# Two transformer layers with three attention branches and a convolution-gated feed-forward block

A Trainium2 kernel in raw Bass, and a series of changes to it. Each change is traced through the code, then its result is given.

For each of two layers the kernel normalises `x`, projects values, runs sixteen head pairs through three differently masked attention branches, projects the mix back into `x`, and applies a convolution-gated feed-forward block in four quarters. The sync engine streams weight pieces into a ring of four slots; the scalar engine makes the high part of each piece, the vector engine makes the low part, and the tensor engine forms three products per piece into two accumulator banks. The scalar engine also does the exponentials and PSUM copies, the vector engine the masks, reciprocals and residual adds, and gpsimd the later squares of `x`, the powers and most low parts of the activations. Every engine runs its own instruction stream, and counting semaphores, some of them seeded by `dve.sem_inc`, order all accesses across engines.

## The inputs

The reference program's inputs, by name, type and shape:

~~~text
x: float32 [1, 256, 2048]
ln_attn: float32 [2, 2048]
w_in: float32 [2, 2048, 5120]
sink_b: float32 [2, 10]
rpb_c: float32 [2, 10, 15, 31]
mix_gain: float32 [2, 2048]
w_out: float32 [2, 2048, 2048]
ln_ffn: float32 [2, 2048]
w_up: float32 [2, 2048, 11264]
conv_w: float32 [2, 3, 11264]
conv_b: float32 [2, 11264]
w_down: float32 [2, 5632, 2048]
ln_final: float32 [2048]
~~~

## The kernel

This version passes the check below. Parts that the changes do not touch are left out, as marked.

~~~python
from contextlib import ExitStack
import numpy as np
import concourse.bass as bass
from concourse import mybir
P = 128
F32 = mybir.dt.float32
F32R = mybir.dt.float32r
ALU = mybir.AluOpType
ACT = mybir.ActivationFunctionType
AX = mybir.AxisListType
DEPTH, D, T, HD, D_FF = 2, 2048, 256, 64, 5632
HA, HB, HC, HKV = 12, 10, 10, 2
WA, WB, WKV, WC = HA * HD, HB * HD, HKV * HD, HC * HD
VCOLS = WA + WKV + WC
EPS = 1e-6
NEG = -1e30
KC = D // P
TT = T // P
NVB = VCOLS // 512
FC = D_FF // P
QUARTERS = 4
FQ = FC // QUARTERS
PA, PB, PC = HA // 2, HB // 2, HC // 2
PAIRS = PA + PB + PC
ROT = 2 * PA + 1 + PB
BRANCHES = ((0, WA), (WA, WB), (WA + WB, WC))
RING = 4
PIECE = 8 * P
PIECE_DOWN = FQ * P
G_V, G_PROJ, G_OUT, G_FFN = 0, 2 * NVB, 2 * NVB + 14, 2 * NVB + 14 + KC // 2
G_UP, G_DOWN = FQ, KC // 4
G_QUARTER = G_UP + G_DOWN
GROUPS = G_FFN + QUARTERS * G_QUARTER
MAIN = G_FFN
R_V, R_PROJ, R_MIX, R_OUT = 0, NVB, NVB + 14, NVB + 14 + KC // 2
R_FFN = R_OUT + KC // 2
R_QUARTER = FQ + KC // 2
ROUNDS = R_FFN + QUARTERS * R_QUARTER
O_LN1, O_MIX, O_LN2, O_CONV, O_SINK = 0, KC, 2 * KC, 3 * KC, 3 * KC + 8 * FC
NPAR = O_SINK + HB
O_COS, O_SIN, O_ROT, O_ID, O_ONE = 0, T, 2 * T, 2 * T + P, 2 * T + 2 * P
O_MASK = 2 * T + 3 * P
NCONST = O_MASK + 3 * TT * T
SEED_SLOT = RING
SEED_ACC = 1
SEED_SCORES = 1
SEED_HEAD = 2
SEED_PAIR = 1
SEED_ROT = 2
SEED_ROT_READ = 1
SEED_PROD = 1
SEED_SQ = 1
def build(nc, xT, w_main, w_up, w_down, bias_c, params, consts, outT):
    with ExitStack() as ctx:
        def sb(name, shape, dt=F32):
            return ctx.enter_context(nc.sbuf_tensor(name, shape, dt))
        def bank(name):
            return ctx.enter_context(nc.psum_tensor(name, [P, 512], F32))
        def sem(name):
            return ctx.enter_context(nc.semaphore(name))
# ... lines 61 to 73 left out
        with nc.sbuf_tensor("bias", [P, HC, TT * T], F32) as bias:
            pass
        act_hi, act_lo = sb("act_hi", [P, FQ, T], F32R), sb("act_lo", [P, FQ, T], F32R)
        par = sb("par", [P, DEPTH * NPAR + KC])
        con = sb("con", [P, NCONST])
        raw = [sb("raw0", [P, T]), sb("raw1", [P, T])]
        q_sb, k_sb = sb("q_sb", [P, T]), sb("k_sb", [P, T])
        rot_sin, rot_cos = sb("rot_sin", [P, T]), sb("rot_cos", [P, T])
        with nc.sbuf_tensor("s_sb", [P, 2, TT * T], F32) as s_sb:
            pass
        gate, value = sb("gate", [P, T]), sb("value", [P, T])
        silu, prod = sb("silu", [P, T]), sb("prod", [P, T])
        pt_sb = sb("pt_sb", [P, 2, TT * T])
        junk = sb("junk", [P, WA])
        mx, nmx = sb("mx", [P, 4]), sb("nmx", [P, 4])
        den, esink, den_all, rden = (sb(n, [P, 4]) for n in ("den", "esink", "den_all", "rden"))
        branch_ssq, branch_ms, branch_r = (sb(n, [P, 3, TT]) for n in ("branch_ssq", "branch_ms", "branch_r"))
        sq, sq_sum = sb("sq", [P, T]), sb("sq_sum", [P, T])
        ms, r_tok = sb("ms", [P, TT]), sb("r_tok", [P, TT])
        silu_first = sb("silu_first", [P, TT])
        minus_half, zeros = sb("minus_half", [P, TT]), sb("zeros", [P, T])
        diag = sb("diag", [P, TT, P])
        cos, sin = con[:, O_COS:O_COS + T], con[:, O_SIN:O_SIN + T]
        rot_m, ident, ones = (con[:, o:o + P] for o in (O_ROT, O_ID, O_ONE))
        mask_a, mask_b, mask_c = (con[:, O_MASK + b * TT * T:O_MASK + (b + 1) * TT * T] for b in range(3))
        landed = [sem(f"landed{s}") for s in range(RING)]
        x_landed, par_landed, id_landed, con_landed, mask_landed, bias_landed, stored = (
            sem(n) for n in ("x_landed", "par_landed", "id_landed", "con_landed", "mask_landed", "bias_landed",
                             "stored"))
        slot_used, v_tile0, rot_ready, scores_ready, transposed, pv_done, ssq_ready, r_ready, mixt_ready = (
            sem(n) for n in ("slot_used", "v_tile0", "rot_ready", "scores_ready", "transposed", "pv_done",
                             "ssq_ready", "r_ready", "mixt_ready"))
        hi_done, exp_done, pt_ready, h_hi_done, branch_sq, mix_hi_done, affine_done, silu_done, act_hi_done = (
            sem(n) for n in ("hi_done", "exp_done", "pt_ready", "h_hi_done", "branch_sq", "mix_hi_done",
                             "affine_done", "silu_done", "act_hi_done"))
        split_done, rot_read, rot_done, masked, maxed, den_done, recip_done, mixed_done = (
            sem(n) for n in ("split_done", "rot_read", "rot_done", "masked", "maxed", "den_done", "recip_done",
                             "mixed_done"))
        ms_done, diag_done, h_done, branch_ms_done, branch_scaled, tap_done = (
            sem(n) for n in ("ms_done", "diag_done", "h_done", "branch_ms_done", "branch_scaled", "tap_done"))
        cos_done, bias_ready, sq_done, sum_done, r_tok_done, branch_r_done, h_lo_done, prod_done, act_lo_done = (
            sem(n) for n in ("cos_done", "bias_ready", "sq_done", "sum_done", "r_tok_done", "branch_r_done",
                             "h_lo_done", "prod_done", "act_lo_done"))
        half_set, zeros_set, mask_begun = sem("half_set"), sem("zeros_set"), sem("mask_begun")
        acc_free = [sem("acc_free0"), sem("acc_free1")]
        def par_col(l, col):
            return par[:, bass.ds(l * NPAR + col, 1)]
        block = ctx.enter_context(nc.Block())
        @block.sync
        def _(sp):
            sp.dma_start(x[:], xT).then_inc(x_landed, 16)
            sp.dma_start(par[:], params).then_inc(par_landed, 16)
            sp.dma_start(con[:, O_ID:O_MASK], consts[:, O_ID:O_MASK]).then_inc(id_landed, 16)
            def load(g, s, src, cols):
                sp.wait_ge(split_done, RING * g + s + 1)
                sp.dma_start(w_raw[:, s, 0:cols], src).then_inc(landed[s], 16)
            with sp.Fori(0, DEPTH) as l:
                with sp.Fori(0, MAIN) as i:
                    for s in range(RING):
                        load(l * GROUPS + i, s, w_main[bass.ds(l * MAIN + i, 1), s].rearrange("a p c -> (a p) c"), PIECE)
                with sp.Fori(0, QUARTERS) as q:
                    with sp.Fori(0, G_UP) as i:
                        for s in range(RING):
                            load(l * GROUPS + q * G_QUARTER + i + G_FFN, s,
                                 w_up[bass.ds(l * FC + q * FQ + i, 1), s].rearrange("a p c -> (a p) c"), PIECE)
                    with sp.Fori(0, G_DOWN) as i:
                        for s in range(RING):
                            load(l * GROUPS + q * G_QUARTER + i + (G_FFN + G_UP), s,
                                 w_down[bass.ds(l * (QUARTERS * G_DOWN) + q * G_DOWN + i, 1), s].rearrange("a p c -> (a p) c"),
                                 PIECE_DOWN)
            for c in range(0, KC, 4):
                sp.wait_ge(h_done, DEPTH * 2 * KC + c + 4)
                sp.dma_start(outT[:, c:c + 4], h_full[:, c:c + 4]).then_inc(stored, 16)
            sp.wait_ge(stored, 16 * KC // 4)
        @block.tensor
        def _(pe):
            def mm3(out, hi, lo, start, stop, stationary_hi, stationary_lo):
                pe.matmul(out, stationary_hi, hi, start=start, stop=False)
                pe.matmul(out, stationary_hi, lo, start=False, stop=False)
                return pe.matmul(out, stationary_lo, hi, start=False, stop=stop)
            def piece_split(g, s):
                pe.wait_ge(split_done, RING * g + s + (SEED_SLOT + 1))
            def acc_taken(l, rnd, b):
                pe.wait_ge(acc_free[b], l * ROUNDS + rnd + SEED_ACC)
            def chunk(l, g, s0, rnd, b, k_ready=None):
                acc_taken(l, rnd, b)
                for k in range(KC):
                    s, kk = s0 + k // 8, k % 8
                    if kk == 0:
                        piece_split(g, s)
                    if k_ready:
                        k_ready(k)
                    w = slice(kk * P, (kk + 1) * P)
                    last = mm3(acc[b][:, 0:T], h_hi[:, k], h_lo[:, k], k == 0, k == KC - 1, w_hi[s][:, w], w_lo[s][:, w])
                    if kk == 7:
                        last.then_inc(slot_used, 1)
            def norm(n):
                for t in range(TT):
                    last = pe.matmul(aux[:, T + t:T + t + 1], sq_sum[:, t * P:(t + 1) * P], ones[:, 0:1],
                                     start=True, stop=True)
                last.then_inc(ssq_ready, 1)
                for t in range(TT):
                    pe.wait_ge(diag_done, 2 * n + t + 1)
                    last = pe.matmul(aux[:, t * P:(t + 1) * P], ones, diag[:, t], start=True, stop=True)
                last.then_inc(r_ready, 1)
            def rotate(l, i, b):
                pe.wait_ge(acc_free[b], l * ROUNDS + i + (R_PROJ + SEED_ACC + 1))
                pe.wait_ge(rot_read, l * ROT + 2 * i + (b + SEED_ROT_READ))
                pe.matmul(aux[:, 0:T], rot_m, raw[b][:], start=True, stop=True).then_inc(rot_ready, 1)
            def scores(l, pair):
                for hh in range(2):
                    pe.wait_ge(masked, l * (2 * PAIRS) + 2 * pair + (hh - 1 + SEED_HEAD))
                    rows = slice(hh * HD, (hh + 1) * HD)
                    for t in range(TT):
                        last = pe.matmul(scores_ps[hh][:, t * T:(t + 1) * T], q_sb[rows, t * P:(t + 1) * P],
                                         k_sb[rows, :], start=True, stop=True)
                    last.then_inc(scores_ready, 1)
            def transposes(l, pair):
                for hh in range(2):
                    pe.wait_ge(exp_done, l * (2 * PAIRS) + 2 * pair + (hh + 1))
                    pe.wait_ge(pt_ready, l * (2 * PAIRS) + 2 * pair + (hh - 1 + SEED_HEAD))
                    for kb in range(TT):
                        for t in range(TT):
                            last = pe.transpose(pt_ps[hh][:, kb * T + t * P:kb * T + (t + 1) * P],
                                                s_sb[:, hh, t * T + kb * P:t * T + (kb + 1) * P], ident)
                    last.then_inc(transposed, 1)
            def values(l, pair, vcol):
                pe.wait_ge(mixed_done, l * PAIRS + pair + SEED_PAIR)
                for hh in range(2):
                    pe.wait_ge(pt_ready, l * (2 * PAIRS) + 2 * pair + (hh + 1 + SEED_HEAD))
                    for t in range(TT):
                        for kb in range(TT):
                            last = pe.matmul(o_ps[:, (hh * TT + t) * HD:(hh * TT + t + 1) * HD],
                                             pt_sb[:, hh, kb * T + t * P:kb * T + (t + 1) * P],
                                             v[:, kb, bass.ds(vcol + hh * HD, HD)], start=kb == 0, stop=kb == TT - 1)
                last.then_inc(pv_done, 1)
            def mix_t(l, c):
                acc_taken(l, R_MIX + c // 2, c % 2)
                for t in range(TT):
                    last = pe.transpose(acc[c % 2][:, t * P:(t + 1) * P], mixed[:, t, c * P:(c + 1) * P], ident)
                last.then_inc(mixt_ready, 1)
            pe.wait_ge(id_landed, 16)
            with pe.Fori(0, DEPTH) as l:
                lg = l * GROUPS
                pe.wait_ge(sum_done, l * (5 * (KC + 1)) + (KC + 1))
                norm(2 * l)
                with pe.Fori(0, NVB) as blk:
                    for half in range(2):
                        for s in range(RING):
                            piece_split(lg + 2 * blk + half, s)
                            for t in range(TT):
                                if half == 0 and s == 0:
                                    acc_taken(l, blk, t)
                                for kk in range(2):
                                    k = half * 8 + s * 2 + kk
                                    if t == 0:
                                        pe.wait_ge(h_lo_done, l * (2 * KC) + (k + 1))
                                    cols = slice(kk * 512, (kk + 1) * 512)
                                    tok = slice(t * P, (t + 1) * P)
                                    pe.matmul(acc[t][:], h_hi[:, k, tok], w_hi[s][:, cols], start=k == 0, stop=False)
                                    pe.matmul(acc[t][:], h_hi[:, k, tok], w_lo[s][:, cols], start=False, stop=False)
                                    last = pe.matmul(acc[t][:], h_lo[:, k, tok], w_hi[s][:, cols], start=False,
                                                     stop=k == KC - 1)
                                if k == KC - 1 and t == 0:
                                    last.then_inc(v_tile0, 1)
                            last.then_inc(slot_used, 1)
                pe.wait_ge(con_landed, 16)
                def step_a(i, pairs_before):
                    chunk(l, lg + i + G_PROJ, 0, i + R_PROJ, 0)
                    if pairs_before >= 1:
                        rotate(l, i - 1, 1)
                    if pairs_before >= 2:
                        transposes(l, i - 2)
                    chunk(l, lg + i + G_PROJ, 2, i + R_PROJ, 1)
                    if pairs_before >= 2:
                        values(l, i - 2, (i - 2) * P)
                    if pairs_before >= 1:
                        pe.wait_ge(rot_done, l * ROT + 2 * i + SEED_ROT)
                        scores(l, i - 1)
                    rotate(l, i, 0)
# ... lines 254 to 275 left out
                def step_c(i):
                    pair, at = PA + PB + i, PA + 3 + i
                    chunk(l, lg + G_PROJ + at, 0, R_PROJ + at, 0)
                    transposes(l, pair - 2)
                    if i == 0:
                        pe.wait_ge(rot_done, l * ROT + ROT + SEED_ROT)
                    else:
                        pe.wait_ge(acc_free[0], l * ROUNDS + (R_PROJ + at + SEED_ACC))
                        pe.wait_ge(acc_free[1], l * ROUNDS + (R_PROJ + at + SEED_ACC))
                    scores(l, pair - 1)
                    chunk(l, lg + G_PROJ + at, 2, R_PROJ + at, 1)
                    values(l, pair - 2, WA if i < 2 else WA + WKV + (i - 2) * P)
# ... lines 288 to 307 left out
                def mix_ready(k):
                    pe.wait_ge(acc_free[k % 2], l * ROUNDS + (R_MIX + k // 2 + SEED_ACC + 1))
                chunk(l, lg + G_OUT, 0, R_OUT, 0, mix_ready)
                chunk(l, lg + G_OUT, 2, R_OUT, 1)
                with pe.Fori(1, KC // 2) as i:
                    chunk(l, lg + i + G_OUT, 0, i + R_OUT, 0)
                    chunk(l, lg + i + G_OUT, 2, i + R_OUT, 1)
                pe.wait_ge(sum_done, l * (5 * (KC + 1)) + 2 * (KC + 1))
                norm(2 * l + 1)
                def h_ready(k):
                    pe.wait_ge(h_lo_done, l * (2 * KC) + (KC + k + 1))
                with pe.Fori(0, QUARTERS) as q:
# ... lines 320 to 325 left out
                    def down(i, first):
                        for s in range(RING):
                            acc_taken(l, r0 + 2 * i + (R_FFN + FQ + s // 2), s % 2)
                            piece_split(g0 + i + (G_FFN + G_UP), s)
                            for k in range(FQ):
                                if first and s == 0:
                                    pe.wait_ge(act_lo_done, l * FC + q * FQ + (k + 1 + SEED_PROD))
                                w = slice(k * P, (k + 1) * P)
                                last = mm3(acc[s % 2][:, 0:T], act_hi[:, k], act_lo[:, k], k == 0, k == FQ - 1,
                                           w_hi[s][:, w], w_lo[s][:, w])
                            last.then_inc(slot_used, 1)
                    down(0, True)
                    with pe.Fori(1, G_DOWN) as i:
                        down(i, False)
            pe.wait_ge(sum_done, DEPTH * 5 * (KC + 1) + (KC + 1))
            norm(2 * DEPTH)
        @block.scalar
        def _(act):
            def hi(g, s, cols=PIECE):
                act.wait_ge(landed[s], 16 * g + 16)
                act.wait_ge(slot_used, RING * g + s + 1)
                act.activation(w_hi[s][:, 0:cols], w_raw[:, s, 0:cols], ACT.Copy).then_inc(hi_done, 1)
            def chunk_ready(g, s):
                act.wait_ge(slot_used, RING * g + s + (SEED_SLOT + 1))
            def norm(n):
                for c in range(KC):
                    act.wait_ge(h_done, n * KC + (c + 1))
                    act.activation(h_hi[:, c], h_full[:, c], ACT.Copy).then_inc(h_hi_done, 1)
            def copy_raw(l, i, b, is_q):
                chunk_ready(l * GROUPS + i + G_PROJ, 1 + 2 * b)
                act.wait_ge(rot_done, l * ROT + 2 * i + (b - 1 + SEED_ROT))
                act.activation(raw[b][:], acc[b][:, 0:T], ACT.Copy,
                               scale=HD ** -0.5 if is_q else 1.0).then_inc(acc_free[b], 1)
            def copy_c(l, i, b):
                chunk_ready(l * GROUPS + (G_PROJ + PA + 3 + i), 1 + 2 * b)
                act.wait_ge(scores_ready, l * (2 * PAIRS) + 2 * (PA + PB + i) + SEED_SCORES)
                act.activation((k_sb if b else q_sb)[:], acc[b][:, 0:T], ACT.Copy,
                               scale=1.0 if b else HD ** -0.5).then_inc(acc_free[b], 1)
            def copy_pt(l, pair):
                for hh in range(2):
                    act.wait_ge(transposed, l * (2 * PAIRS) + 2 * pair + (hh + 1 + SEED_HEAD))
                    act.wait_ge(pv_done, l * PAIRS + pair + SEED_PAIR)
                    act.activation(pt_sb[:, hh], pt_ps[hh][:], ACT.Copy).then_inc(pt_ready, 1)
            def exps(l, pair, sink=None):
                act.wait_ge(recip_done, l * PAIRS + pair + SEED_PAIR)
                for hh in range(2):
# ... lines 372 to 375 left out
                    for t in range(TT):
                        at = slice(t * T, (t + 1) * T)
                        last = act.activation(s_sb[:, hh, at], s_sb[:, hh, at], ACT.Exp,
                                              bias=nmx[:, 2 * hh + t:2 * hh + t + 1],
                                              accum_out=den[:, 2 * hh + t:2 * hh + t + 1])
                    last.then_inc(exp_done, 1)
            def branch_squares(l, br):
                o, w = BRANCHES[br]
                last_pair = (PA, PA + PB, PAIRS)[br]
                act.wait_ge(mixed_done, l * PAIRS + (last_pair + SEED_PAIR))
                for t in range(TT):
                    act.wait_ge(branch_sq, 3 * TT * l + (TT * br + t + SEED_SQ))
                    act.activation(junk[:, 0:w], mixed[:, t, o:o + w], ACT.Square,
                                   accum_out=branch_ssq[:, br, t:t + 1]).then_inc(branch_sq, 1)
            def mix_hi(l, c):
                act.wait_ge(mixt_ready, l * KC + (c + 1))
                act.activation(h_hi[:, c], acc[c % 2][:, 0:T], ACT.Copy,
                               scale=par_col(l, O_MIX + c)).then_inc(mix_hi_done, 1)
            act.wait_ge(half_set, 1)
            act.wait_ge(x_landed, 16)
            for t in range(4):
                tok = slice(t * T // 4, (t + 1) * T // 4)
                act.activation(h_full[:, :, tok], x[:, :, tok], ACT.Square).then_inc(sq_done, KC // 4)
            for s in range(RING):
                hi(0, s)
            act.wait_ge(par_landed, 16)
            with act.Fori(0, DEPTH) as l:
                lg = l * GROUPS
                norm(2 * l)
                with act.Fori(0, NVB) as blk:
                    for s in range(RING):
                        hi(lg + 2 * blk + 1, s)
                    for s in range(RING - 1):
                        hi(lg + 2 * blk + 2, s)
                    act.wait_ge(v_tile0, NVB * l + blk + 1)
# ... lines 411 to 413 left out
                def step_a(i, pairs_before):
                    g = lg + i + (G_PROJ + 1)
                    hi(g, 0)
                    hi(g, 1)
                    copy_raw(l, i, 0, True)
                    if pairs_before >= 2:
                        copy_pt(l, i - 2)
                    hi(g, 2)
                    hi(g, 3)
                    copy_raw(l, i, 1, False)
                    if pairs_before >= 1:
                        exps(l, i - 1)
# ... lines 426 to 446 left out
                for i in range(PC):
# ... lines 448 to 453 left out
                    hi(g, 2)
                    exps(l, pair - 1, sink=PB - 1 if i == 0 else None)
                    hi(g, 3)
                    copy_c(l, i, 1)
# ... lines 458 to 462 left out
                exps(l, PAIRS - 1)
                for c in range(PA):
                    mix_hi(l, c)
                copy_pt(l, PAIRS - 1)
                for c in range(PA, PA + PB):
                    mix_hi(l, c)
                branch_squares(l, 2)
                for c in range(PA + PB, KC):
                    mix_hi(l, c)
                act.activation(silu_first[:], minus_half[:], ACT.Silu)
                with act.Fori(0, KC // 2) as i:
                    for s in range(RING):
                        hi(lg + i + (G_OUT + 1), s)
                norm(2 * l + 1)
                with act.Fori(0, QUARTERS) as q:
                    g0 = lg + q * G_QUARTER
                    def up(j, cols):
                        g = g0 + j + (G_FFN + 1)
                        f = q * FQ + j
# ... lines 482 to 485 left out
                        act.activation(gate[:], acc[0][:, 0:T], ACT.Identity,
                                       scale=par[:, bass.ds(col + (O_CONV + 1), 1)],
                                       bias=par[:, bass.ds(col + (O_CONV + 3), 1)]).then_inc(affine_done, 1)
                        hi(g, 2, cols)
                        act.wait_ge(acc_free[0], l * ROUNDS + q * R_QUARTER + j + (R_FFN + SEED_ACC + 1))
                        act.wait_ge(prod_done, l * FC + f + SEED_PROD)
                        act.activation(silu[:], gate[:], ACT.Silu).then_inc(silu_done, 1)
                        hi(g, 3, cols)
                        chunk_ready(g - 1, 3)
                        act.activation(value[:], acc[1][:, 0:T], ACT.Identity,
                                       scale=par[:, bass.ds(col + (O_CONV + 5), 1)],
                                       bias=par[:, bass.ds(col + (O_CONV + 7), 1)]).then_inc(affine_done, 1)
                        act.wait_ge(prod_done, l * FC + f + (SEED_PROD + 1))
                        act.activation(act_hi[:, bass.ds(j, 1)].rearrange("p a t -> p (a t)"), prod[:],
# ... lines 500 to 510 left out
        def _(dve):
            def lo(g, s, cols=PIECE):
                dve.wait_ge(hi_done, RING * g + s + 1)
                dve.tensor_tensor(w_lo[s][:, 0:cols], w_raw[:, s, 0:cols], w_hi[s][:, 0:cols].bitcast(F32),
                                  ALU.subtract).then_inc(split_done, 1)
            def norm(n, gains):
                dve.wait_ge(ssq_ready, n + 1)
                dve.tensor_scalar(ms[:], aux[:, T:T + TT], 1.0 / D, EPS, ALU.mult, ALU.add).then_inc(ms_done, 1)
                dve.wait_ge(r_tok_done, n + 1)
                for t in range(TT):
                    dve.tensor_scalar(diag[:, t], ident, r_tok[:, t:t + 1], None, ALU.mult).then_inc(diag_done, 1)
                dve.wait_ge(r_ready, n + 1)
                for c in range(KC):
                    dve.scalar_tensor_tensor(h_full[:, c], x[:, c], gains(c), aux[:, 0:T], ALU.mult,
                                             ALU.mult).then_inc(h_done, 1)
            def rotated(l, i, b, pair, is_q):
                dve.wait_ge(rot_ready, l * ROT + 2 * i + (b + 1))
                dve.wait_ge(rot_done, l * ROT + 2 * i + (b + SEED_ROT))
                dve.tensor_tensor(rot_sin[:], aux[:, 0:T], sin, ALU.mult).then_inc(rot_read, 1)
                dve.wait_ge(rot_read, l * ROT + 2 * i + (b + SEED_ROT_READ + 1))
                dve.wait_ge(cos_done, l * ROT + 2 * i + (b + 1))
                dve.wait_ge(scores_ready, l * (2 * PAIRS) + 2 * pair + SEED_SCORES)
                dve.tensor_tensor((q_sb if is_q else k_sb)[:], rot_sin[:], rot_cos[:], ALU.add).then_inc(rot_done, 1)
            def mask(l, pair, masks, sink=None):
                for hh in range(2):
                    dve.wait_ge(scores_ready, l * (2 * PAIRS) + 2 * pair + (hh + 1 + SEED_SCORES))
# ... lines 537 to 549 left out
                    last.then_inc(maxed, 1)
            def recip(l, pair, sink=None):
                dve.wait_ge(exp_done, l * (2 * PAIRS) + 2 * pair + 2)
                total = den
                if sink is not None:
                    dve.tensor_tensor(den_all[:], den[:], esink[:], ALU.add).then_inc(den_done, 1)
                    dve.wait_ge(den_done, PB * l + (sink + 1))
                    total = den_all
                dve.wait_ge(mixed_done, l * PAIRS + pair + SEED_PAIR)
                dve.reciprocal(rden[:], total[:]).then_inc(recip_done, 1)
            def outputs(l, pair):
                dve.wait_ge(recip_done, l * PAIRS + pair + (1 + SEED_PAIR))
                dve.wait_ge(pv_done, l * PAIRS + pair + (1 + SEED_PAIR))
                to = mixed[:, :, bass.ds(pair * P, P)].rearrange("p t (h d) -> p h t d", h=2)
                dve.tensor_tensor(to, o_ps[:, 0:2 * TT * HD].rearrange("p (h t d) -> p h t d", h=2, t=TT),
                                  rden[:].rearrange("p (h t) -> p h t", h=2).unsqueeze(3).to_broadcast([P, 2, TT, HD]),
                                  ALU.mult).then_inc(mixed_done, 1)
            def branch_norm(l, br):
                o, w = BRANCHES[br]
                dve.wait_ge(branch_sq, 3 * TT * l + (TT * br + TT + SEED_SQ))
                dve.tensor_scalar(branch_ms[:, br], branch_ssq[:, br], 1.0 / w, EPS, ALU.mult,
                                  ALU.add).then_inc(branch_ms_done, 1)
                dve.wait_ge(branch_r_done, 3 * l + (br + 1))
                for t in range(TT):
                    last = dve.tensor_scalar(mixed[:, t, o:o + w], mixed[:, t, o:o + w], branch_r[:, br, t:t + 1], None,
                                             ALU.mult)
                last.then_inc(branch_scaled, 1)
            def mix_lo(l, c):
                dve.wait_ge(mix_hi_done, l * KC + (c + 1))
                dve.scalar_tensor_tensor(h_lo[:, c], acc[c % 2][:, 0:T], par_col(l, O_MIX + c),
                                         h_hi[:, c].bitcast(F32), ALU.mult, ALU.subtract).then_inc(acc_free[c % 2], 1)
            def add_to_x(g, s, m, b, squared):
                dve.wait_ge(slot_used, RING * g + s + (SEED_SLOT + 1))
                dve.wait_ge(sq_done, squared)
                xm = x[:, bass.ds(m, 1)].rearrange("p a t -> p (a t)")
                dve.tensor_tensor(xm, acc[b][:, 0:T], xm, ALU.add).then_inc(acc_free[b], 1)
            for s_, n in ((slot_used, SEED_SLOT), (split_done, SEED_SLOT), (acc_free[0], SEED_ACC),
                          (acc_free[1], SEED_ACC), (scores_ready, SEED_SCORES), (transposed, SEED_HEAD),
                          (masked, SEED_HEAD), (pt_ready, SEED_HEAD), (pv_done, SEED_PAIR), (recip_done, SEED_PAIR),
                          (mixed_done, SEED_PAIR), (rot_done, SEED_ROT), (rot_read, SEED_ROT_READ),
                          (prod_done, SEED_PROD), (act_lo_done, SEED_PROD), (branch_sq, SEED_SQ)):
                dve.sem_inc(s_, n)
            dve.wait_ge(id_landed, 16)
            dve.wait_ge(par_landed, 16)
            for t in range(4):
                dve.wait_ge(sq_done, (t + 1) * KC // 4)
                tok = slice(t * T // 4, (t + 1) * T // 4)
                dve.tensor_reduce(sq_sum[:, tok], h_full[:, :, tok].rearrange("p k t -> p t k"), AX.X,
                                  ALU.add).then_inc(sum_done, KC // 4 + t // 3)
            for s in range(RING):
                lo(0, s)
            with dve.Fori(0, DEPTH) as l:
                lg = l * GROUPS
                norm(2 * l, lambda c: par_col(l, O_LN1 + c))
                with dve.Fori(0, 2 * NVB) as i:
                    for s in range(RING):
                        lo(lg + i + 1, s)
                dve.wait_ge(con_landed, 16)
                dve.wait_ge(mask_landed, 16)
                masks_a, masks_b = (mask_a, mask_a), (mask_b, mask_b)
                def step_a(i, pairs_before):
                    g = lg + i + (G_PROJ + 1)
                    lo(g, 0)
                    if pairs_before >= 2:
                        recip(l, i - 2)
                    if pairs_before >= 1:
                        rotated(l, i - 1, 1, i - 1, False)
                    lo(g, 1)
                    lo(g, 2)
                    lo(g, 3)
                    if pairs_before >= 2:
                        outputs(l, i - 2)
                    if pairs_before >= 1:
                        mask(l, i - 1, masks_a)
                    rotated(l, i, 0, i, True)
# ... lines 625 to 638 left out
                rotated(l, PA, 1, PA, True)
                for j in range(1, PB):
                    r = 2 * PA + 1 + j
                    g = lg + (G_PROJ + r // 2 + 1)
                    lo(g, 2 * (r % 2))
                    lo(g, 2 * (r % 2) + 1)
                    recip(l, PA + j - 2, sink=j - 2 if j >= 2 else None)
                    mask(l, PA + j - 1, masks_b, sink=j - 1)
                    rotated(l, r // 2, r % 2, PA + j, True)
                    outputs(l, PA + j - 2)
                for i in range(PC):
                    g = lg + (G_PROJ + PA + 3 + i + 1)
                    pair = PA + PB + i
                    if i == 1:
                        dve.wait_ge(bias_ready, HC * (l + 1))
                    recip(l, pair - 2, sink=PB - 2 + i if i < 2 else None)
                    lo(g, 0)
                    lo(g, 1)
                    if i == 0:
                        mask(l, pair - 1, masks_b, sink=PB - 1)
                    else:
                        mask(l, pair - 1, (bias[:, 2 * i - 2], bias[:, 2 * i - 1]))
                    lo(g, 2)
                    lo(g, 3)
                    outputs(l, pair - 2)
                    if i == 2:
                        branch_norm(l, 0)
                    if i == 4:
                        branch_norm(l, 1)
                recip(l, PAIRS - 2)
                mask(l, PAIRS - 1, (bias[:, HC - 2], bias[:, HC - 1]))
                outputs(l, PAIRS - 2)
# ... lines 671 to 688 left out
                with dve.Fori(0, QUARTERS) as q:
                    g0 = lg + q * G_QUARTER
                    def up(j, cols):
# ... lines 692 to 694 left out
                        for b, u in ((0, gate), (1, value)):
# ... lines 696 to 698 left out
                            dve.scalar_tensor_tensor(u[:, 1:T], acc[b][:, 0:T - 1],
                                                     par[:, bass.ds(col + (O_CONV + 4 * b), 1)], u[:, 1:T],
                                                     ALU.mult, ALU.add).then_inc(tap_done, 1)
                            dve.wait_ge(tap_done, l * (2 * FC) + 2 * f + (b + 1))
                            dve.scalar_tensor_tensor(u[:, 0:T - 1], acc[b][:, 1:T],
                                                     par[:, bass.ds(col + (O_CONV + 4 * b + 2), 1)], u[:, 0:T - 1],
                                                     ALU.mult, ALU.add).then_inc(acc_free[b], 1)
                    with dve.Fori(0, FQ - 1) as j:
                        up(j, PIECE)
                    up(FQ - 1, PIECE_DOWN)
                    def down(i, s):
                        add_to_x(g0 + i + (G_FFN + G_UP), s, 4 * i + s, s % 2,
                                 l * (5 * KC) + q * KC + 4 * i + (KC + s + 1))
# ... lines 712 to 714 left out
                            down(i, s)
                    for s in range(RING):
                        down(G_DOWN - 1, s)
                    with dve.If(g0 + (G_FFN + G_QUARTER) < DEPTH * GROUPS):
                        for s in range(RING):
                            lo(g0 + (G_FFN + G_QUARTER), s)
            norm(2 * DEPTH, lambda c: par[:, DEPTH * NPAR + c:DEPTH * NPAR + c + 1])
        @block.gpsimd
        def _(pool):
            pool.memset(minus_half[:], -0.5).then_inc(half_set, 1)
            pool.memset(zeros[:], 0.0).then_inc(zeros_set, 1)
            pool.wait_ge(zeros_set, 1)
            def squares_begin():
                pool.tensor_tensor(sq_sum[:], zeros[:], zeros[:], ALU.add).then_inc(sum_done, 1)
            def square(n, c):
                xc = x[:, bass.ds(c, 1)].rearrange("p a t -> p (a t)")
                pool.wait_ge(sum_done, n * (KC + 1) + c + 1)
                pool.tensor_tensor(sq[:], xc, xc, ALU.mult).then_inc(sq_done, 1)
                pool.wait_ge(sq_done, n * KC + c + 1)
                pool.tensor_tensor(sq_sum[:], sq_sum[:], sq[:], ALU.add).then_inc(sum_done, 1)
            def norm(n):
                pool.wait_ge(ms_done, n + 1)
                pool.tensor_tensor(r_tok[:], ms[:], minus_half[:], ALU.pow).then_inc(r_tok_done, 1)
            def h_los(n):
                for c in range(KC):
                    pool.wait_ge(h_hi_done, n * KC + (c + 1))
                    pool.tensor_tensor(h_lo[:, c], h_full[:, c], h_hi[:, c].bitcast(F32),
                                       ALU.subtract).then_inc(h_lo_done, 1)
            def cos_product(l, i, b):
                pool.wait_ge(acc_free[b], l * ROUNDS + i + (R_PROJ + SEED_ACC + 1))
                pool.wait_ge(rot_done, l * ROT + 2 * i + (b + SEED_ROT))
                pool.tensor_tensor(rot_cos[:], raw[b][:], cos, ALU.mult).then_inc(cos_done, 1)
            def branch_rsqrt(l, br):
                pool.wait_ge(branch_ms_done, 3 * l + (br + 1))
                pool.tensor_tensor(branch_r[:, br], branch_ms[:, br], minus_half[:], ALU.pow).then_inc(branch_r_done, 1)
            pool.wait_ge(half_set, 1)
            pool.wait_ge(x_landed, 16)
            pool.dma_start(con[:, 0:O_ID], consts[:, 0:O_ID]).then_inc(con_landed, 16)
            pool.dma_start(con[:, O_MASK:NCONST], consts[:, O_MASK:NCONST]).then_inc(mask_landed, 16)
            with pool.Fori(0, DEPTH) as l:
                pool.dma_start(bias[:], bias_c[bass.ds(l, 1)].rearrange("a p h c -> (a p) h c")).then_inc(bias_landed, 16)
                norm(2 * l)
                h_los(2 * l)
                pool.wait_ge(con_landed, 16)
                pool.wait_ge(mask_landed, 16)
                pool.wait_ge(bias_landed, 16 * l + 16)
                for hc in range(HC):
                    pool.tensor_tensor(bias[:, hc], bias[:, hc], mask_c, ALU.add).then_inc(bias_ready, 1)
                with pool.Fori(0, ROT // 2) as i:
                    cos_product(l, i, 0)
                    cos_product(l, i, 1)
                for br in range(3):
                    branch_rsqrt(l, br)
                pool.wait_ge(ssq_ready, 2 * l + 1)
                squares_begin()
                with pool.Fori(0, KC // 2) as i:
                    for b in range(2):
                        pool.wait_ge(acc_free[b], l * ROUNDS + i + (R_OUT + SEED_ACC + 1))
                        square(5 * l + 1, 2 * i + b)
                norm(2 * l + 1)
                h_los(2 * l + 1)
                with pool.Fori(0, QUARTERS) as q:
# ... lines 777 to 787 left out
                    with pool.Fori(0, FQ) as j:
                        ffn(j)
                    pool.wait_ge(sum_done, (5 * l + q + 2) * (KC + 1))
                    pool.wait_ge(ssq_ready, 2 * l + 2)
                    squares_begin()
                    with pool.Fori(0, KC // 2) as i:
                        for b in range(2):
                            pool.wait_ge(acc_free[b], l * ROUNDS + q * R_QUARTER + i + (R_FFN + FQ + SEED_ACC + 1))
                            square(5 * l + q + 2, 2 * i + b)
            norm(2 * DEPTH)
def _constants():
    f32 = np.float32
    inv = (f32(10000.0) ** (-np.arange(0, HD, 2, dtype=f32) / f32(HD))).astype(f32)
    ang = np.arange(T, dtype=f32)[:, None] * inv[None, :]
    four = np.tile(ang.T, (4, 1))
    swap = np.zeros((P, P), f32)
    half = HD // 2
    for base in (0, HD):
        for d in range(half):
            swap[base + half + d, base + d] = -1.0
            swap[base + d, base + half + d] = 1.0
    q, k = np.arange(T)[:, None], np.arange(T)[None, :]
    times = np.zeros((T, T))
    for window, r in ((128, 1), (512, 4), (2048, 16)):
        times += (q % r == k % r) & (np.abs(q // r - k // r) <= window // (2 * r))
    m_a = np.where(times > 0, np.log(np.maximum(times, 1.0)), NEG)
    m_b = np.where(np.abs(q - k) <= 128, 0.0, NEG)
    start = np.clip(q % 64 - 8, 0, 64 - 16)
    m_c = np.where((k % 64 >= start) & (k % 64 < start + 16), 0.0, NEG)
    tiled = [m.reshape(TT, P, T).transpose(1, 0, 2).reshape(P, TT * T).astype(f32) for m in (m_a, m_b, m_c)]
    return np.ascontiguousarray(np.concatenate(
        [np.cos(four), np.sin(four), swap, np.eye(P, dtype=f32), np.ones((P, P), f32), *tiled], 1).astype(f32))
def _chunks(w):
    n = w.shape[1] // P
    return w.reshape(2, 8, P, n, P).transpose(3, 0, 2, 1, 4).reshape(n, 2, P, PIECE)
def kernel(**inputs):
    import concourse.bacc as bacc
    from concourse.bass_utils import run_bass_kernel_spmd
    a = {k: np.asarray(v_) for k, v_ in inputs.items()}
    heads_b = [j + h * PB for j in range(PB) for h in range(HKV)]
    w_main, w_up, w_down, params, biases = [], [], [], [], []
    at = np.cumsum([0, WA, WA, WA, WB, WKV, WKV, WC, WC, WC])
    row = np.arange(T)
# ... lines 831 to 837 left out
        def by_turns(wq, wk):
            return np.stack([_chunks(wq), _chunks(wk)], 1).reshape(-1, P, PIECE)
# ... lines 840 to 870 left out
    args = [nc.dram_tensor(n, v_.shape, F32, kind="ExternalInput").ap() for n, v_ in arrays.items()]
    args.append(nc.dram_tensor("out_y", (P, KC, T), F32, kind="ExternalOutput").ap())
# ... lines 873 to 877 left out
~~~

## The check

Each version is built for the chip and then run in the instruction-level simulator with its race detector on. The run must end, and the outputs must be finite and agree with the reference within bounds. A version can fail by a data race (a PSUM bank conflict among them), a semaphore race, a deadlock, NaN or inf, wrong values, a read of memory that it has not written, or a refusal by the build. The simulator fills memory that was never written with NaN and refuses most reads of bytes that still belong to an earlier tile.

## Change 1, to the kernel above

~~~diff
--- before.py
+++ after.py
@@ -7,7 +7,6 @@
 F32R = mybir.dt.float32r
 ALU = mybir.AluOpType
 ACT = mybir.ActivationFunctionType
-AX = mybir.AxisListType
 DEPTH, D, T, HD, D_FF = 2, 2048, 256, 64, 5632
 HA, HB, HC, HKV = 12, 10, 10, 2
 WA, WB, WKV, WC = HA * HD, HB * HD, HKV * HD, HC * HD
@@ -97,9 +96,8 @@
         rot_m, ident, ones = (con[:, o:o + P] for o in (O_ROT, O_ID, O_ONE))
         mask_a, mask_b, mask_c = (con[:, O_MASK + b * TT * T:O_MASK + (b + 1) * TT * T] for b in range(3))
         landed = [sem(f"landed{s}") for s in range(RING)]
-        x_landed, par_landed, id_landed, con_landed, mask_landed, bias_landed, stored = (
-            sem(n) for n in ("x_landed", "par_landed", "id_landed", "con_landed", "mask_landed", "bias_landed",
-                             "stored"))
+        x_landed, par_landed, con_landed, bias_landed, stored = (
+            sem(n) for n in ("x_landed", "par_landed", "con_landed", "bias_landed", "stored"))
         slot_used, v_tile0, rot_ready, scores_ready, transposed, pv_done, ssq_ready, r_ready, mixt_ready = (
             sem(n) for n in ("slot_used", "v_tile0", "rot_ready", "scores_ready", "transposed", "pv_done",
                              "ssq_ready", "r_ready", "mixt_ready"))
@@ -122,8 +120,6 @@
         @block.sync
         def _(sp):
             sp.dma_start(x[:], xT).then_inc(x_landed, 16)
-            sp.dma_start(par[:], params).then_inc(par_landed, 16)
-            sp.dma_start(con[:, O_ID:O_MASK], consts[:, O_ID:O_MASK]).then_inc(id_landed, 16)
             def load(g, s, src, cols):
                 sp.wait_ge(split_done, RING * g + s + 1)
                 sp.dma_start(w_raw[:, s, 0:cols], src).then_inc(landed[s], 16)
@@ -212,7 +208,7 @@
                 for t in range(TT):
                     last = pe.transpose(acc[c % 2][:, t * P:(t + 1) * P], mixed[:, t, c * P:(c + 1) * P], ident)
                 last.then_inc(mixt_ready, 1)
-            pe.wait_ge(id_landed, 16)
+            pe.wait_ge(con_landed, 16)
             with pe.Fori(0, DEPTH) as l:
                 lg = l * GROUPS
                 pe.wait_ge(sum_done, l * (5 * (KC + 1)) + (KC + 1))
@@ -237,7 +233,6 @@
                                 if k == KC - 1 and t == 0:
                                     last.then_inc(v_tile0, 1)
                             last.then_inc(slot_used, 1)
-                pe.wait_ge(con_landed, 16)
                 def step_a(i, pairs_before):
                     chunk(l, lg + i + G_PROJ, 0, i + R_PROJ, 0)
                     if pairs_before >= 1:
@@ -391,14 +386,9 @@
                 act.wait_ge(mixt_ready, l * KC + (c + 1))
                 act.activation(h_hi[:, c], acc[c % 2][:, 0:T], ACT.Copy,
                                scale=par_col(l, O_MIX + c)).then_inc(mix_hi_done, 1)
-            act.wait_ge(half_set, 1)
-            act.wait_ge(x_landed, 16)
-            for t in range(4):
-                tok = slice(t * T // 4, (t + 1) * T // 4)
-                act.activation(h_full[:, :, tok], x[:, :, tok], ACT.Square).then_inc(sq_done, KC // 4)
+            act.wait_ge(par_landed, 16)
             for s in range(RING):
                 hi(0, s)
-            act.wait_ge(par_landed, 16)
             with act.Fori(0, DEPTH) as l:
                 lg = l * GROUPS
                 norm(2 * l)
@@ -469,7 +459,6 @@
                 branch_squares(l, 2)
                 for c in range(PA + PB, KC):
                     mix_hi(l, c)
-                act.activation(silu_first[:], minus_half[:], ACT.Silu)
                 with act.Fori(0, KC // 2) as i:
                     for s in range(RING):
                         hi(lg + i + (G_OUT + 1), s)
@@ -589,13 +578,9 @@
                           (mixed_done, SEED_PAIR), (rot_done, SEED_ROT), (rot_read, SEED_ROT_READ),
                           (prod_done, SEED_PROD), (act_lo_done, SEED_PROD), (branch_sq, SEED_SQ)):
                 dve.sem_inc(s_, n)
-            dve.wait_ge(id_landed, 16)
+            dve.wait_ge(con_landed, 16)
             dve.wait_ge(par_landed, 16)
-            for t in range(4):
-                dve.wait_ge(sq_done, (t + 1) * KC // 4)
-                tok = slice(t * T // 4, (t + 1) * T // 4)
-                dve.tensor_reduce(sq_sum[:, tok], h_full[:, :, tok].rearrange("p k t -> p t k"), AX.X,
-                                  ALU.add).then_inc(sum_done, KC // 4 + t // 3)
+            dve.wait_ge(x_landed, 16)
             for s in range(RING):
                 lo(0, s)
             with dve.Fori(0, DEPTH) as l:
@@ -604,8 +589,6 @@
                 with dve.Fori(0, 2 * NVB) as i:
                     for s in range(RING):
                         lo(lg + i + 1, s)
-                dve.wait_ge(con_landed, 16)
-                dve.wait_ge(mask_landed, 16)
                 masks_a, masks_b = (mask_a, mask_a), (mask_b, mask_b)
                 def step_a(i, pairs_before):
                     g = lg + i + (G_PROJ + 1)
@@ -721,6 +704,8 @@
             norm(2 * DEPTH, lambda c: par[:, DEPTH * NPAR + c:DEPTH * NPAR + c + 1])
         @block.gpsimd
         def _(pool):
+            pool.dma_start(con[:], consts).then_inc(con_landed, 16)
+            pool.dma_start(par[:], params).then_inc(par_landed, 16)
             pool.memset(minus_half[:], -0.5).then_inc(half_set, 1)
             pool.memset(zeros[:], 0.0).then_inc(zeros_set, 1)
             pool.wait_ge(zeros_set, 1)
@@ -748,15 +733,15 @@
                 pool.wait_ge(branch_ms_done, 3 * l + (br + 1))
                 pool.tensor_tensor(branch_r[:, br], branch_ms[:, br], minus_half[:], ALU.pow).then_inc(branch_r_done, 1)
             pool.wait_ge(half_set, 1)
+            pool.wait_ge(con_landed, 16)
             pool.wait_ge(x_landed, 16)
-            pool.dma_start(con[:, 0:O_ID], consts[:, 0:O_ID]).then_inc(con_landed, 16)
-            pool.dma_start(con[:, O_MASK:NCONST], consts[:, O_MASK:NCONST]).then_inc(mask_landed, 16)
+            squares_begin()
+            for c in range(KC):
+                square(0, c)
             with pool.Fori(0, DEPTH) as l:
                 pool.dma_start(bias[:], bias_c[bass.ds(l, 1)].rearrange("a p h c -> (a p) h c")).then_inc(bias_landed, 16)
                 norm(2 * l)
                 h_los(2 * l)
-                pool.wait_ge(con_landed, 16)
-                pool.wait_ge(mask_landed, 16)
                 pool.wait_ge(bias_landed, 16 * l + 16)
                 for hc in range(HC):
                     pool.tensor_tensor(bias[:, hc], bias[:, hc], mask_c, ALU.add).then_inc(bias_ready, 1)
~~~

The change loads `con` and `par` whole from the gpsimd queue under `con_landed` and `par_landed`, moves the first squares and their sum onto gpsimd, and drops the write of `silu_first`. Two things are to be checked: whether every reader of `con`, `par` and `x` waits for the load it needs, and whether `sq_done` and `sum_done` reach the counts that later waits expect.

`pe.wait_ge(con_landed, 16)` stands before the tensor engine's layer loop, ahead of its uses of `ones`, `ident` and `rot_m`. The vector engine passes `con_landed`, `par_landed` and `x_landed` at 16 before `lo(0, s)`, so its reads of `ident`, `sin`, the masks, the gains and `x` follow. gpsimd passes `con_landed` and `x_landed` before `squares_begin()`, and the scalar engine passes `par_landed` before its loop. Each semaphore has one DMA adding 16, and all three DMAs are issued ahead of any wait on their queues, so every one of these waits can end and covers its reads.

`squares_begin()` adds 1 to `sum_done` and the sixteen `square(0, c)` calls add 16. That is 17, as the four reductions gave with 4 + 4 + 4 + 5, and the tensor engine's first wait needs `KC + 1` = 17. `sq_done` gets 16 single increments where four of `KC // 4` stood. Inside `square(0, c)` both waits ask for `c + 1`, supplied by the gpsimd instructions just before. Round 1 again starts from 17 and 16, so the later thresholds keep their meaning.

Verdict: it passes the check.

Result: the version passed the check.

## Change 2, to the kernel above

~~~diff
--- before.py
+++ after.py
@@ -212,7 +212,7 @@
                 for t in range(TT):
                     last = pe.transpose(acc[c % 2][:, t * P:(t + 1) * P], mixed[:, t, c * P:(c + 1) * P], ident)
                 last.then_inc(mixt_ready, 1)
-            pe.wait_ge(id_landed, 16)
+            pe.wait_ge(con_landed, 16)
             with pe.Fori(0, DEPTH) as l:
                 lg = l * GROUPS
                 pe.wait_ge(sum_done, l * (5 * (KC + 1)) + (KC + 1))
@@ -237,7 +237,6 @@
                                 if k == KC - 1 and t == 0:
                                     last.then_inc(v_tile0, 1)
                             last.then_inc(slot_used, 1)
-                pe.wait_ge(con_landed, 16)
                 def step_a(i, pairs_before):
                     chunk(l, lg + i + G_PROJ, 0, i + R_PROJ, 0)
                     if pairs_before >= 1:
~~~

The change makes the tensor engine wait for `con_landed` instead of `id_landed` before its layer loop, and removes its later `con_landed` wait. Two things are to be checked: whether every tensor-engine read of `ident`, `ones` and `rot_m` is ordered after the load that brings it, and whether `con_landed` reaches 16 without depending on tensor-engine work placed after the wait.

With `T` = 256, `rot_m` occupies columns 512 to 640 of `con`, `ident` 640 to 768 and `ones` 768 to 896. The load `con[:, 0:O_ID]`, which signals `con_landed`, therefore brings `rot_m`; `con[:, O_ID:O_MASK]`, under `id_landed`, brings the other two. The new wait covers `rot_m` directly, before the loop.

For `ident` and `ones`, the loop opens with a wait for `sum_done` at 17. The vector engine's four reductions supply exactly 4 + 4 + 4 + 5 = 17, and they stand behind `dve.wait_ge(id_landed, 16)`. gpsimd's first `squares_begin()` cannot contribute, since gpsimd waits before it for `ssq_ready`, which the tensor engine raises only inside `norm`. So the 17 proves that the `id_landed` load is complete before `norm` reads `ones`, and `ident` is read later still.

`con_landed` is raised by gpsimd after `half_set`, from its own memset, and `x_landed`, from the sync engine's first DMA. Neither needs the tensor engine, so the count reaches 16 and the wait ends.

Verdict: it passes the check.

Result: the version passed the check.

## Change 3, on top of change 1

This one passes the check and is taken as given; later changes start from it.

~~~diff
--- before.py
+++ after.py
@@ -89,7 +89,6 @@
         branch_ssq, branch_ms, branch_r = (sb(n, [P, 3, TT]) for n in ("branch_ssq", "branch_ms", "branch_r"))
         sq, sq_sum = sb("sq", [P, T]), sb("sq_sum", [P, T])
         ms, r_tok = sb("ms", [P, TT]), sb("r_tok", [P, TT])
-        silu_first = sb("silu_first", [P, TT])
         minus_half, zeros = sb("minus_half", [P, TT]), sb("zeros", [P, T])
         diag = sb("diag", [P, TT, P])
         cos, sin = con[:, O_COS:O_COS + T], con[:, O_SIN:O_SIN + T]
~~~

## Change 4, on top of change 3

~~~diff
--- before.py
+++ after.py
@@ -633,7 +633,6 @@
                     pair = PA + PB + i
                     if i == 1:
                         dve.wait_ge(bias_ready, HC * (l + 1))
-                    recip(l, pair - 2, sink=PB - 2 + i if i < 2 else None)
                     lo(g, 0)
                     lo(g, 1)
                     if i == 0:
@@ -794,7 +793,8 @@
     times = np.zeros((T, T))
     for window, r in ((128, 1), (512, 4), (2048, 16)):
         times += (q % r == k % r) & (np.abs(q // r - k // r) <= window // (2 * r))
-    m_a = np.where(times > 0, np.log(np.maximum(times, 1.0)), NEG)
+    with np.errstate(divide="ignore"):
+        m_a = np.where(times > 0, np.log(times), NEG)
     m_b = np.where(np.abs(q - k) <= 128, 0.0, NEG)
     start = np.clip(q % 64 - 8, 0, 64 - 16)
     m_c = np.where((k % 64 >= start) & (k % 64 < start + 16), 0.0, NEG)
~~~

The change removes the `recip` call from the vector engine's loop over `PC`, and computes `m_a` from `np.log(times)` with the divide warning suppressed. Two things are to be checked: whether `recip_done` and `rden` advance once per pair as `exps` and `outputs` require, and whether `m_a` holds finite values equal to the earlier ones wherever `times` is zero.

`recip(l, pair)` adds 1 to `recip_done`, which is seeded with 1, and `outputs(l, pair)` waits for `pair + 2`. The last call before the `PC` loop is at `j` = 4, for pair `PA + 4 - 2` = 8, and brings the count to 10. The deleted call supplied pairs 9 to 13; the next one left is `recip(l, PAIRS - 2)`, behind the whole loop.

In layer 0 at `i` = 0, `g` = 6 + 6 + 3 + 1 = 16. The scalar engine issues `hi(g, 2)`, which brings `hi_done` to 4·16 + 3 = 67, and enters `exps` for pair 10, which waits for `recip_done` at 10 + 1 = 11. The count is 10, so `hi(g, 3)` is not reached. The vector engine finishes `lo(g, 2)` and at `lo(g, 3)` waits for `hi_done` at 68, which that `hi(g, 3)` would supply. It stands before every remaining `recip`, so each engine waits for the other. `outputs(l, 9)` lacks the same count but lies behind `lo(g, 3)`.

For `m_a`, `times` counts windows, so the clamp changed nothing above zero, and `np.where` puts `NEG` at zeros. The circle alone stops the run.

Verdict: it deadlocks.

Result: the version deadlocked.

~~~text
DeadlockException: Deadlock detected!
simulate(): machine quiescent with 7 timeline(s) still parked — deadlock:
  Core 0: DVE waits for ACT, ACT waits for DVE.
  The program has branches, so an instruction said to be still to come may never run.
  Core 0: DVE is stuck at I-5737 (TensorTensor, kernel.py:502): hi_done (Sem118) is 67 and must be >= 68. ACT I-3512 (Activation, kernel.py:341) adds 1 on each pass of its loop, and ACT is stuck in that loop at I-4116; 71 more instructions would add to it.
  Core 0: ACT is stuck at I-4116 (EventSemaphore, just before kernel.py:368): recip_done (Sem133) is 10 and must be >= 11. DVE I-5275 (Reciprocal, kernel.py:547) adds 1 on each pass of its loop, and DVE is stuck in that loop at I-5737; 7 more instructions would add to it.
[cut]
~~~
